# A change to a kernel

A Trainium2 kernel in raw Bass. Each change is traced through the code before it is run; then its result is given, and at the end why.

## The inputs

From the reference program:

~~~python
D_MODEL = 1024
BATCH = 1
SEQ = 512
DEPTH = 1
DEC_BATCH = 8
DEC_SEQ = 1
PAST_LEN = 4096
PAGE_SIZE = 128
SSM_GROUP_CH = 16
SSM_GROUPS = 24
SSM_DIM = SSM_GROUPS * SSM_GROUP_CH
SSM_STATE = 64
N_HEADS = 8
HEAD_DIM = 64
KV_HEADS = 2
ATTN_DIM = N_HEADS * HEAD_DIM
KV_DIM = KV_HEADS * HEAD_DIM
CMP_BLOCK = 32
CMP_HIDDEN = 64
SEL_BLOCK = 64
N_SELECT = 8
WINDOW = 512
QUERY_BLOCK = 128
FORCE_BONUS = 1e4
CONV_DIM = 384
CONV_WIDTH = 3
N_EXPERT_GROUPS = 4
EXPERTS_PER_GROUP = 4
N_EXPERTS = N_EXPERT_GROUPS * EXPERTS_PER_GROUP
TOP_K = 2
D_FF_EXPERT = 256
RMS_EPS = 1e-6
N_IN = SSM_DIM + ATTN_DIM + 6 * KV_DIM + 3 * N_HEADS + 3 * CONV_DIM + 3 * D_MODEL
kernel_name = "hybrid_s5_nsa_shortconv_hiermoe_step"
~~~

The reference program's inputs, by name, type and shape:

~~~text
x_prompt: float32 [1, 512, 1024]
x_sample: float32 [8, 1, 1024]
cache_kv: float32 [1, 320, 128, 4, 2, 64]
page_table: int32 [8, 32]
cache_win: float32 [1, 8, 512, 2, 2, 64]
state_ssm: float32 [1, 8, 24, 64, 2]
state_conv: float32 [1, 8, 2, 384]
norm_attn_g: float32 [1, 1024]
w_in: float32 [1, 1024, 5912]
ssm_a_re: float32 [1, 24, 64]
ssm_a_im: float32 [1, 24, 64]
ssm_log_dt: float32 [1, 24]
ssm_b_re: float32 [1, 24, 64, 16]
ssm_b_im: float32 [1, 24, 64, 16]
ssm_c_re: float32 [1, 24, 16, 64]
ssm_c_im: float32 [1, 24, 16, 64]
ssm_d: float32 [1, 384]
ssm_w_glu: float32 [1, 384, 384]
ssm_b_glu: float32 [1, 384]
cmp_pe: float32 [1, 2, 32, 64]
cmp_w1: float32 [1, 2, 2048, 64]
cmp_w2: float32 [1, 2, 64, 64]
conv_w: float32 [1, 3, 384]
w_br_ssm: float32 [1, 384, 1024]
w_br_attn: float32 [1, 512, 1024]
w_br_conv: float32 [1, 384, 1024]
w_out: float32 [1, 1024, 1024]
norm_ffn_g: float32 [1, 1024]
w_router_group: float32 [1, 1024, 4]
b_router_group: float32 [1, 4]
w_router_expert: float32 [1, 1024, 16]
b_router_expert: float32 [1, 16]
moe_w_gate: float32 [1, 16, 1024, 256]
moe_w_up: float32 [1, 16, 1024, 256]
moe_w_down: float32 [1, 16, 256, 1024]
norm_final_g: float32 [1024]
~~~

## The kernel

This version passes the check below. Parts that the changes do not touch are left out, as marked.

~~~python
from contextlib import ExitStack
import numpy as np
import concourse.bass as bass
from concourse import mybir
from concourse.alu_op_type import AluOpType as ALU
F32 = mybir.dt.float32
F32R = mybir.dt.float32r
I32 = mybir.dt.int32
U32 = mybir.dt.uint32
ACT = mybir.ActivationFunctionType
AX_X = mybir.AxisListType.X
P = 128
D = 1024
KD = D // P
SEQ = 512
NB = 8
T = SEQ + NB
HALF = T // 2
PAST = 4096
PAGE = 128
PAGES = PAST // PAGE
HD = 64
HEADS = 8
KVH = 2
GRP = HEADS // KVH
CB = 32
NCB = PAST // CB
SELB = 64
WINDOW = 512
SLOTS = 8
SG = 24
SC = 16
ST = SG * SC // P
SN = SG * 64 // P
N_EXP = 16
FF = 256
EPS = 1e-6
TURN = 4096
SIN_SCALE = 6.2831850
HUGE = 1e30
N_POOL = 320
N_STORED = 3
BRANCH_K = (3, 3, 4)
Z_U, Z_Q, Z_KV, Z_CB, Z_CC, Z_CX = 0, 3, 7, 13, 16, 19
NZ = 22
CHUNKS = ((0, HALF), (HALF, T))
def cody_waite(x, bits):
    parts = []
    for _ in range(2):
        m, e = np.frexp(x)
        part = float(np.ldexp(np.round(m * 2.0**bits), e - bits))
        parts.append(part)
        x = x - part
    return parts + [float(x)]
class Chain:
    def __init__(self, engine, sem):
        self.engine, self.sem, self.n = engine, sem, 0
    def __call__(self, ins):
        self.n += 1
        ins.then_inc(self.sem, 1)
        self.engine.wait_ge(self.sem, self.n)
def constants():
# ... lines 63 to 76 left out
    return {
# ... lines 78 to 89 left out
        "iota": np.tile(np.arange(PAGES), (P, 1)),
        "group": np.stack([g, g == 0, g == 1], 1),
        "npos": np.tile(-at, (P, 1)),
        "rank": np.tile([4.0, 3.0, 2.0, 1.0], (P, 1)),
# ... lines 94 to 100 left out
def pack():
    at, n, rows_ = {}, 0, {}
    for name, v in constants().items():
        v = v.reshape(v.shape[0], -1).astype(np.float32)
        at[name], rows_[name] = (n, n + v.shape[1]), v
        n += v.shape[1]
    out = np.zeros((P, n), np.float32)
    for name, (a, b) in at.items():
        out[0:rows_[name].shape[0], a:b] = rows_[name]
    return at, n, out
CST, CST_N, CST_ARRAY = pack()
def build(nc, io):
    ctx = ExitStack()
    with ctx:
        mixers = ExitStack()
        def sb(name, shape, dt=F32, stack=ctx):
            return stack.enter_context(nc.sbuf_tensor(name, shape, dt))
        def sem(name):
            return ctx.enter_context(nc.semaphore(name))
        bank = [ctx.enter_context(nc.psum_tensor(f"bank{i}", [P, 512], F32)) for i in range(8)]
        H = sb("H", [P, KD, T], stack=mixers)
        Z = sb("Z", [P, NZ, T], stack=mixers)
        W_RING = sb("W_RING", [P, 2, KD, P], stack=mixers)
        CMP = sb("CMP", [P, 2, PAGES * 256], stack=mixers)
        X = CMP[:, 1, 0:KD * T].rearrange("p (k t) -> p k t", k=KD)
        WORK = sb("WORK", [P, 12, 512], stack=mixers)
        TWICE = sb("TWICE", [P, 3200], stack=mixers)
        tvec = TWICE[:, 0:SEQ]
        w_glu = TWICE[:, 512:1664].rearrange("p (k n) -> p k n", k=ST)
        BT = TWICE[:, 1664:2432].rearrange("p (c r n) -> p c r n", c=ST, r=2)
        CT = TWICE[:, 2432:3200].rearrange("p (i r n) -> p i r n", i=SN, r=2)
        VC = TWICE[:, 0:1024].rearrange("p (b n) -> p b n", b=NB)
        CB2 = TWICE[:, 1024:2064].rearrange("p (e t) -> p e t", e=2)
        QN = TWICE[0:NB, 2064:2576]
        sm = TWICE[:, 2576:3088]
        AUX = sb("AUX", [P, 4 * T], stack=mixers)
        mixers.close()
        HL = sb("HL", [P, KD, T], F32R)
        GL1 = sb("GL1", [P, 2, KD, FF], F32R)
        sb("gap_z0", [P, 8 * T - 4096])
        AL = [sb(f"AL{j}", [P, 2, T], F32R) for j in range(2)]
# ... lines 142 to 146 left out
        WL = [sb(f"WL{j}", [P, 2, D], F32R) for j in range(2)]
# ... lines 148 to 151 left out
        HH = sb("HH", [P, KD, T], F32R)
# ... lines 153 to 161 left out
        GL, AH = [GL0, GL1], [AH0, AH1]
        GH = [[GH0[:, 0], GH0[:, 1]], [GH1_GATE[:], GH1_UP[:]]]
        WH = [[WH0[:, 0], WH0[:, 1]], [WH1_0[:], WH1_1[:]]]
        def wide(x):
            return x.bitcast(F32)
# ... lines 167 to 211 left out
        WF = WORK[:, :, :].rearrange("p a b -> p (a b)")
        ZF = Z[:, :, :].rearrange("p a b -> p (a b)")
        def cc(name, rows=P):
            a, b = CST[name]
            return cst[0:rows, a:b]
        identity = cc("ident")
        KCT = ZF[:, 20 * T:20 * T + 1024].rearrange("p (b n) -> p b n", b=NB)
        XPT = W_RING[:, :, :, :].rearrange("p w k n -> p w (k n)")
        tmpx = XPT[:, 0].rearrange("p (k s n) -> p k s n", k=2, s=2)
        XP = XPT[:, 1].rearrange("p (k g r b) -> p k g r b", k=2, g=2, r=16)
        VN = WF[:, 0:1024].rearrange("p (b k n) -> p b k n", b=2, k=4)
        Sb = [WF[:, 1024 + 512 * j:1536 + 512 * j] for j in range(2)]
        Ex = [WF[:, 2048 + 512 * j:2560 + 512 * j] for j in range(2)]
        PT = [WF[:, 3072 + 512 * j:3584 + 512 * j] for j in range(2)]
        SCc, PTC, VB, YN = (WF[:, 4096 + 512 * j:4608 + 512 * j] for j in range(4))
        M = WF[:, 0:KD * T].rearrange("p (n t) -> p n t", n=KD)
        KG, VG = (CMP[:, 0, 4096 * j:4096 * (j + 1)] for j in range(2))
        KW, VW = (CMP[:, 1, 4096 * j:4096 * (j + 1)] for j in range(2))
        KVT = [[KG, VG], [KW, VW]]
        LATE = WF[:, KD * T:]
        QR = LATE[:, 0:256].rearrange("p (m d) -> p m d", m=GRP)
        SE = LATE[:, 256:768].rearrange("p (b m n) -> p b m n", b=2, m=GRP)
        O2 = LATE[:, 768:1280].rearrange("p (b m d) -> p b m d", b=2, m=GRP)
        KN = LATE[0:NB, 1280:1792].rearrange("p (s n) -> p s n", s=4)
        rt = LATE[0:104, 0:240].rearrange("p (a j k) -> p a j k", a=12, j=5)
        comb = LATE[0:104, 240:320].rearrange("p (j e) -> p j e", j=5)
        lg = LATE[0:104, 320:420].rearrange("p (j e) -> p j e", j=5)
        stT = TWICE[0:2 * GRP, 1024:1280].rearrange("p (a n) -> p a n", a=2)
        cu = rstd[:]
        HID = W_RING[:, 0, 0:4, :].rearrange("p (b k) n -> p b (k n)", b=2)
        combT = ZF[0:N_EXP, 12 * T:13 * T]
        WB = ZF[:, 20 * T:20 * T + 1024].rearrange("p (s k n) -> p s k n", s=2, k=4)
        SG = AUX[:, 0:2 * T].rearrange("p (s t) -> p s t", s=2)
        BB = AUX[:, 2 * T:4 * T].rearrange("p (s t) -> p s t", s=2)
        GU = [r.rearrange("p (w k f) -> p w k f", w=2, k=KD) for r in (CMP[:, 0, 0:4096], ZF[:, 0:4096])]
        WD = [CMP[:, 0, 4096 + 2048 * j:6144 + 2048 * j].rearrange("p (f n) -> p f n", f=2) for j in range(2)]
        A = [ZF[:, (8 + 2 * j) * T:(10 + 2 * j) * T].rearrange("p (f t) -> p f t", f=2) for j in range(2)]
        PROD = ZF[:, 3 * T:3 * T + 4096]
# ... lines 250 to 312 left out
        x_again, mo_done, mo_ready, win_stored = sem("x_again"), sem("mo_done"), sem("mo_ready"), sem("win_stored")
        lg_done, rx_ready, re_ready, comb_ready, ct_done, ct_ready, comb_stored = (
            sem(n) for n in ("lg_done", "rx_ready", "re_ready", "comb_ready", "ct_done", "ct_ready", "comb_stored"))
        gu_in, wd_in, cb_in = ([sem(f"{n}{j}") for j in range(2)] for n in ("gu_in", "wd_in", "cb_in"))
        gu_done, silu_ready, up_ready, a_ready, dn_done, dn_ready = (
            sem(n) for n in ("gu_done", "silu_ready", "up_ready", "a_ready", "dn_done", "dn_ready"))
        hh_ready, hl_ready, gh_ready, gl_ready, wh_ready, wl_ready, ah_ready, al_ready = (
            sem(n) for n in ("hh_ready", "hl_ready", "gh_ready", "gl_ready", "wh_ready", "wl_ready", "ah_ready",
# ... lines 321 to 333 left out
        def par(k, i=None):
            return spar[:, k, :] if i is None else spar[:, k, i:i + 1]
        beside = [[t for t in (3 + 2 * i, 4 + 2 * i) if t < NZ] for i in range(SN)]
        N_UNITS = 64
        def unit(n):
            return n // 16, n // 8 % 2, n % 8, (n // 16 + 1) * P
        block = ctx.enter_context(nc.Block())
        def load_pages(engine, s, b, first, groups, arrived, later):
            with engine.Fori(0, groups) as i:
                at = [engine.value_load(ptab[0:1, bass.ds(s * PAGES + first + 8 * i + 2 * j, 1)], min_val=0,
                                        max_val=N_POOL - 1) for j in range(4)]
                if later:
                    engine.wait_ge(hid_done, s)
                for j in range(4):
                    engine.dma_start(CMP[:, b, bass.ds((first + 8 * i + 2 * j) * 256, 256)],
                                     io["cmp"][bass.ds(at[j], 1)].rearrange("o p n -> p (o n)")).then_inc(arrived, 16)
        @block.sync
        def _(sp):
# ... lines 352 to 359 left out
            for t in range(NZ):
# ... lines 361 to 368 left out
                if t == 1:
# ... lines 370 to 379 left out
                    sp.dma_start(pt8[:], io["pt8"]).then_inc(cst_in, 16)
            with sp.Fori(1, 4) as i:
                for b in range(2):
                    load_pages(sp, 2 * i + b, b, 0, PAGES // 8, pages_in[b], True)
# ... lines 384 to 390 left out
            def new_row(sem_, dst, s, pos):
                for g in range(KVH):
                    sp.dma_start(dst[SLOTS * g + SLOTS - 1::16, pos * HD:pos * HD + HD],
                                 KN[:, s, g * HD:g * HD + HD]).then_inc(sem_, 16)
# ... lines 395 to 399 left out
            sp.wait_ge(qs_done, 1)
            def merge_loads(br, first):
                nk = BRANCH_K[br]
                with sp.Fori(first, 4) as i:
                    for b in range(2):
                        q = 8 * br + 2 * i + b
                        if br or first:
                            sp.wait_ge(mz_done, q - 1)
                            sp.wait_ge(mb_done, q - 1)
                        sp.dma_start(W_RING[:, b], io["w_m"][bass.ds(q, 1)].rearrange("o p k n -> p (o k) n"))\
                            .then_inc(w_in[b], 16)
                        sp.dma_start(WB[:, b, 0:nk], io[f"w_b{br}"][bass.ds(2 * i + b, 1)]
                                     .rearrange("o p k n -> p (o k) n")).then_inc(wb_in[b], 16)
# ... lines 413 to 431 left out
            for b in range(2):
                sp.wait_ge(mz_done, 23 + b)
                sp.dma_start(W_RING[:, b], io["w_o"][b]).then_inc(w_in[b], 16)
            with sp.Fori(1, 4) as i:
                for b in range(2):
                    sp.wait_ge(mo_done, 2 * i)
# ... lines 438 to 441 left out
            sp.dma_start(WD[1], io["w_d"][1]).then_inc(wd_in[1], 16)
            sp.wait_ge(ct_ready, 2)
            sp.dma_start(io["comb"], combT).then_inc(comb_stored, 16)
            sp.wait_ge(comb_stored, 16)
            def comb_load(b, e):
                sp.dma_start(CB2[:, b, :], io["comb"][bass.ds(e, 1), :].to_broadcast([P, T])).then_inc(cb_in[b], 16)
            comb_load(0, 0)
            comb_load(1, 1)
            with sp.Fori(1, N_EXP // 2) as i:
                for b in range(2):
                    e = 2 * i + b
# ... lines 453 to 465 left out
        def _(pool):
# ... lines 467 to 505 left out
            pool.dma_start(io["o_hlast"], hlast[:]).then_inc(stored, 16)
            with pool.Fori(1, 4) as i:
                for b in range(2):
                    load_pages(pool, 2 * i + b, b, 1, PAGES // 8, odd_pages_in[b], True)
# ... lines 510 to 518 left out
            for br in range(3):
                with pool.Fori(0, 4) as i:
                    for b in range(2):
                        q = 8 * br + 2 * i + b
                        pool.wait_ge(mb_ready, q + 2)
                        out = M[:, bass.ds(2 * i + b, 1), :].rearrange("p o t -> p (o t)")
                        if br == 0:
                            pool.tensor_tensor(out, SG[:, b], BB[:, b], ALU.mult).then_inc(mm_ready, 1)
                        else:
                            pool.tensor_tensor(SG[:, b], SG[:, b], BB[:, b], ALU.mult).then_inc(pool_step, 1)
                            pool.wait_ge(pool_step, step.n + 8 * (br - 1) + 2 * i + b + 1)
                            pool.tensor_tensor(out, out, SG[:, b], ALU.add).then_inc(mm_ready, 1)
            pool.wait_ge(lg_done, 1)
            for k in range(KD):
                pool.wait_ge(hh_ready, k + 1)
                pool.tensor_tensor(HL[:, k, :], H[:, k, :], wide(HH[:, k, :]), ALU.subtract).then_inc(hl_ready, 1)
            with pool.Fori(0, N_EXP // 2) as i:
                for b in range(2):
                    e = 2 * i + b
# ... lines 538 to 549 left out
        def rms_scalar(act, n, src):
            for k in range(KD):
                act.activation(H[:, k, :], src(k), ACT.Square).then_inc(sq_ready, 1)
            act.wait_ge(ms_ready, n + 1)
            for c, (a, b) in enumerate(CHUNKS):
                act.activation(rstd[:, a:b], bank[c][:, 0:HALF], ACT.Sqrt, bias=epsb[:],
                               scale=1.0 / D).then_inc(rms_ready, 1)
        def rms_tensor(pe, n):
            for k in range(KD):
                pe.wait_ge(sq_ready, KD * n + k + 1)
                for c, (a, b) in enumerate(CHUNKS):
                    mm = pe.matmul(bank[c][:, 0:HALF], ones[:], H[:, k, a:b], start=(k == 0), stop=(k == KD - 1))
            mm.then_inc(ms_ready, 1)
        def rms_vector(dve, step, n, src, dst):
            dve.wait_ge(rms_ready, 2 * (n + 1))
            step(dve.reciprocal(rstd[:], rstd[:]))
            for k in range(KD):
                dve.scalar_tensor_tensor(dst(k), src(k), gains[:, n, k:k + 1], rstd[:], ALU.mult,
                                         ALU.mult).then_inc(norm_ready, 1)
        @block.scalar
        def _(act):
# ... lines 571 to 573 left out
            def z_copy(t):
                act.wait_ge(z_done, t + 1)
                for c, (a, b) in enumerate(CHUNKS):
                    mm = act.activation(Z[:, t, a:b], bank[2 * (t % 2) + c][:, 0:HALF], ACT.Copy,
                                        scale=HD**-0.5 if Z_Q <= t < Z_KV else 1.0)
                mm.then_inc(z_ready, 1)
            def sincos(u, a, s, c, n):
                act.wait_ge(ang_ready, n)
                act.activation(s, u, ACT.Sin, scale=SIN_SCALE).then_inc(trig_ready, 1)
                act.activation(c, a, ACT.Sin, scale=-SIN_SCALE, bias=halfpi[:]).then_inc(trig_ready, 1)
# ... lines 584 to 634 left out
            def pt_copy(n):
                L = unit(n)[3]
                act.wait_ge(t_done, n + 1)
                if n >= 2:
                    act.wait_ge(pv_done, n - 1)
                act.activation(PT[n % 2][:, 0:L], bank[2 + n % 2][:, 0:L], ACT.Copy).then_inc(pt_ready, 1)
            def yt_copy(qt):
                act.wait_ge(yt_done, qt + 1)
                act.activation(Z[:, Z_CC:Z_CC + GRP, qt * P:(qt + 1) * P],
                               bank[7][:, :].rearrange("p (m q) -> p m q", m=GRP), ACT.Copy).then_inc(yt_ready, 1)
            def hid_gelu(smp):
                act.wait_ge(hid_done, smp + 2)
                act.wait_ge(kc_done, smp + 1)
                act.activation(HID[:, smp % 2, :], bank[7][:, 0:2 * NCB], ACT.Gelu_apprx_tanh, bias=cbias[:])\
                    .then_inc(hid_ready, 1)
            def kc_copy(smp):
                act.wait_ge(kc_done, smp + 2)
                act.activation(KCT[:, smp, :], bank[7][:, 2 * NCB:3 * NCB], ACT.Copy).then_inc(kc_ready, 1)
                act.activation(VC[:, smp, :], bank[7][:, 3 * NCB:4 * NCB], ACT.Copy).then_inc(kc_ready, 1)
            for n in range(N_UNITS):
                qt, br, pos, L = unit(n)
                at = n % 16
                act.wait_ge(sb_ready, n + 1)
                if n >= 2:
                    act.wait_ge(t_done, n - 1)
                act.activation(Ex[n % 2][:, 0:L], Sb[n % 2][:, 0:L], ACT.Exp, bias=nmax[:, n:n + 1],
                               accum_out=lsum[:, n:n + 1]).then_inc(e_ready, 1)
                if n >= 1:
                    pt_copy(n - 1)
                if at == 0 and qt:
                    hid_gelu(2 * qt - 1)
                if at == 1 and qt:
                    kc_copy(2 * qt - 1)
                if at == 3 and qt:
                    yt_copy(qt - 1)
                if at == 9:
                    hid_gelu(2 * qt)
                if at == 10:
                    kc_copy(2 * qt)
            pt_copy(N_UNITS - 1)
            hid_gelu(NB - 1)
            kc_copy(NB - 1)
            yt_copy(3)
            act.wait_ge(ss_ready, 1)
            act.activation(sm[0:64, 64:192], sm[0:64, 64:192], ACT.Exp, bias=small[0:64, 0:1],
                           accum_out=small[0:64, 1:2]).then_inc(es_ready, 1)
            act.sem_inc(mz_ready, 1)
            act.sem_inc(mb_ready, 1)
            def merge_copies(br):
                with act.Fori(0, 4) as i:
                    for b in range(2):
                        q = 8 * br + 2 * i + b
                        act.wait_ge(mz_done, q + 1)
                        act.wait_ge(mm_ready, q + 1)
                        for c, (lo, hi_) in enumerate(CHUNKS):
                            mm = act.activation(SG[:, b, lo:hi_], bank[c][:, 0:HALF], ACT.Sigmoid)
                        mm.then_inc(mz_ready, 1)
                        act.wait_ge(mb_done, q + 1)
                        for c, (lo, hi_) in enumerate(CHUNKS):
                            mm = act.activation(BB[:, b, lo:hi_], bank[2 + c][:, 0:HALF], ACT.Copy)
                        mm.then_inc(mb_ready, 1)
            def chunk_exp(n):
                act.wait_ge(se_ready, n + 1)
                act.activation(SE[:, 1 - n].rearrange("p m n -> p (m n)"), SE[:, 1 - n].rearrange("p m n -> p (m n)"),
                               ACT.Exp).then_inc(ex_ready, 1)
            merge_copies(0)
            chunk_exp(0)
            merge_copies(1)
            chunk_exp(1)
            act.wait_ge(w8_ready, 1)
            act.activation(stT[:, 0, :], stT[:, 0, :], ACT.Exp).then_inc(ew_ready, 1)
            merge_copies(2)
            def gu_high(b, uses):
                act.wait_ge(gu_in[b], 16 * uses)
                for w in range(2):
                    act.activation(GH[b][w], GU[b][:, w], ACT.Copy).then_inc(gh_ready, 1)
            act.wait_ge(mm_ready, 26)
            gu_high(0, 1)
            act.wait_ge(mo_ready, KD + 2)
            act.wait_ge(mz_done, 24)
            rms_scalar(act, 1, lambda k: X[:, k, :])
            for k in range(KD):
                act.wait_ge(norm_ready, KD + k + 1)
                act.activation(HH[:, k, :], H[:, k, :], ACT.Copy).then_inc(hh_ready, 1)
            act.wait_ge(rx_ready, 1)
            act.activation(rt[:, 0], rt[:, 0], ACT.Exp).then_inc(re_ready, 1)
            act.wait_ge(rx_ready, 2)
            act.activation(rt[:, 1], rt[:, 1], ACT.Exp).then_inc(re_ready, 1)
            def silu(e, b, f):
                act.wait_ge(gu_done, 2 * e + f + 1)
                if f == 0:
                    act.wait_ge(dn_ready, 8 * e + 1)
                for c, (lo, hi_) in enumerate(CHUNKS):
                    mm = act.activation(A[b][:, f, lo:hi_], bank[4 * ((b + f) % 2) + c][:, 0:HALF], ACT.Silu)
                mm.then_inc(silu_ready, 1)
            def down_high(e, b, uses):
                act.wait_ge(wd_in[b], 16 * uses)
                for f in range(2):
                    act.activation(WH[b][f], WD[b][:, f, :], ACT.Copy).then_inc(wh_ready, 1)
                for f in range(2):
                    act.wait_ge(a_ready, 2 * e + f + 1)
                    act.activation(AH[b][:, f, :], A[b][:, f, :], ACT.Copy).then_inc(ah_ready, 1)
            with act.Fori(0, N_EXP // 2 - 1) as i:
                for b in range(2):
                    silu(2 * i + b, b, 0)
                    gu_high(1 - b, i + 1 + b)
                    silu(2 * i + b, b, 1)
                    down_high(2 * i + b, b, i + 1)
            silu(N_EXP - 2, 0, 0)
            gu_high(1, N_EXP // 2)
            silu(N_EXP - 2, 0, 1)
            down_high(N_EXP - 2, 0, N_EXP // 2)
            silu(N_EXP - 1, 1, 0)
            silu(N_EXP - 1, 1, 1)
            down_high(N_EXP - 1, 1, N_EXP // 2)
            act.wait_ge(dn_ready, 8 * N_EXP + 9)
            rms_scalar(act, 2, lambda k: X[:, k, :])
        @block.vector
        def _(dve):
# ... lines 754 to 776 left out
            def angle(i):
                if i >= 1:
                    dve.wait_ge(trig_ready, 4 + 2 * i)
                step(dve.tensor_scalar(kint, tvec, par(MH, i), None, ALU.mult))
                step(dve.scalar_tensor_tensor(kf, tvec, par(MH, i), kint, ALU.mult, ALU.subtract))
                step(dve.scalar_tensor_tensor(uu, tvec, par(RR, i), kf, ALU.mult, ALU.add))
                step(dve.tensor_scalar(kint, uu, 1.0, None, ALU.mult))
                step(dve.tensor_tensor(uu, uu, kint, ALU.subtract))
                step(dve.scalar_tensor_tensor(au, uu, -1.0, uu, ALU.mult, ALU.max))
                dve.sem_inc(ang_ready, 1)
# ... lines 787 to 806 left out
            for i in range(SN):
# ... lines 808 to 816 left out
                R, I = bank[4][:, :], bank[5][:, :]
# ... lines 818 to 845 left out
            def row(k):
                return spar[:, k, :].unsqueeze(2).broadcast_to([P, SN, NB])
            def madd(dst, terms):
                t0, t1 = stmp[:, 0], stmp[:, 1]
                for n, (k, x, sub) in enumerate(terms):
                    step(dve.tensor_tensor(t0 if n == 0 else t1, x, row(k), ALU.mult))
                    if n:
                        last = n == len(terms) - 1
                        step(dve.tensor_tensor(dst if last else t0, t0, t1, ALU.subtract if sub else ALU.add))
            madd(hlast[:, :, 0, 1:], [(ABR, h0[:, :, 0], 0), (ABI, h0[:, :, 1], 1),
                                      (CR, RIs[:, :, 0], 0), (CI, RIs[:, :, 1], 1)])
# ... lines 857 to 878 left out
            for g in range(KVH):
                def of_g(x):
                    return x.rearrange("p (a g c) -> p a g c", g=KVH, c=16)[:, :, g, :]
                step(dve.tensor_tensor(of_g(SCc), bank[6 if g == 0 else 1][:, 0:256]
                                       .rearrange("p (a c) -> p a c", c=16), of_g(cc("bias_p")), ALU.add))
            step(dve.tensor_reduce(cmax[:], sc3, AX_X, ALU.max))
# ... lines 885 to 894 left out
            def combine(qt):
# ... lines 896 to 908 left out
                def weighted(out, o, b):
                    step(dve.tensor_tensor(out.rearrange("p (h d) -> p h d", d=HD),
                                           o.rearrange("p (h d) -> p h d", d=HD),
                                           wts[:, b].unsqueeze(2).broadcast_to([P, HEADS, HD]), ALU.mult))
                dve.wait_ge(oc_done, qt + 1)
                if qt:
                    dve.wait_ge(yt_done, qt)
                else:
                    dve.wait_ge(ptc_done, 1)
                weighted(YN, bank[6][:, :], 0)
# ... lines 919 to 999 left out
            for n, br in enumerate((1, 0)):
                if br:
                    dve.wait_ge(kn_in_w, 64)
                    dve.wait_ge(qs_done, 1)
                else:
                    dve.wait_ge(kn_in, 64)
                K, V = (x.rearrange("p (n d) -> p n d", d=HD) for x in KVT[br])
                for m in range(GRP):
                    step(dve.tensor_tensor(P3, K, QR[:, m].unsqueeze(1).broadcast_to([P, SELB, HD]), ALU.mult))
                    step(dve.tensor_reduce(SE[:, br, m, :], P3, AX_X, ALU.add))
                    step(dve.scalar_tensor_tensor(SE[:, br, m, :], cc("dist_w") if br else dsel, -2.0**-(m + 1),
                                                  SE[:, br, m, :], ALU.mult, ALU.add))
                step(dve.tensor_reduce(stat[:, 0, GRP * br:GRP * br + GRP], SE[:, br], AX_X, ALU.max))
# ... lines 1013 to 1024 left out
            def per_group(x):
                return x.unsqueeze(2).broadcast_to([8, 16, SLOTS])
            step(dve.tensor_reduce(stW[:, 0], by_group[0], AX_X, ALU.max))
            step(dve.tensor_tensor(by_group[0], by_group[0], per_group(stW[:, 0]), ALU.subtract))
            dve.sem_inc(w8_ready, 1)
            dve.wait_ge(ew_ready, 1)
            step(dve.tensor_tensor(stT[:, 1], stT[:, 1], stT[:, 0], ALU.mult))
            step(dve.tensor_reduce(stW[:, 1], by_group[1], AX_X, ALU.add))
            step(dve.tensor_scalar(stW[:, 1], stW[:, 1], 1.0, None, ALU.max))
            step(dve.reciprocal(stW[:, 2], stW[:, 1]))
            step(dve.tensor_tensor(by_group[0], by_group[0], per_group(stW[:, 2]), ALU.mult))
            dve.sem_inc(wn_ready, 1)
            dve.wait_ge(wn_done, 1)
            step(dve.tensor_copy(wn[:], bank[6][:, 256:264]))
            o2v = O2.rearrange("p b m d -> p (b m) d")
            step(dve.tensor_tensor(o2v, o2v, wn[:].unsqueeze(2).broadcast_to([P, 8, HD]), ALU.mult))
            dve.sem_inc(o2_scaled, 1)
            dve.wait_ge(ot_done, 1)
            for g in range(KVH):
                r = slice(g * HD, g * HD + HD)
                step(dve.tensor_tensor(ya[r, 0], bank[5][r, P:P + 64].rearrange("p (b h) -> p h b", h=HEADS)
                                       [:, GRP * g:GRP * g + GRP, :], gbc[r, 0], ALU.mult))
            step(dve.tensor_tensor(ya[:, 1:3].rearrange("p a m b -> p (a m b)"), bank[7][:, 64:128],
                                   gbc[:, 1:3].rearrange("p a m b -> p (a m b)"), ALU.mult))
            step(dve.tensor_tensor(ya[:, 0], ya[:, 0], ya[:, 1], ALU.add))
            step(dve.tensor_tensor(Z[:, Z_CC:Z_CC + GRP, SEQ:T], ya[:, 0], ya[:, 2], ALU.add))
            dve.sem_inc(ya_ready, 1)
            dve.sem_inc(mo_ready, 2)
            dve.wait_ge(x_again, 48)
            with dve.Fori(0, 4) as i:
                for b in range(2):
                    dve.wait_ge(mo_done, 2 * i + b + 1)
                    for c, (lo, hi_) in enumerate(CHUNKS):
                        x = X[:, bass.ds(2 * i + b, 1), lo:hi_].rearrange("p o t -> p (o t)")
                        mm = dve.tensor_tensor(x, x, bank[2 * b + c][:, 0:HALF], ALU.add)
                    mm.then_inc(mo_ready, 1)
            def gu_low(e, b):
                for w in range(2):
                    dve.wait_ge(gh_ready, 2 * e + w + 1)
                    dve.tensor_tensor(GL[b][:, w], GU[b][:, w], wide(GH[b][w]), ALU.subtract).then_inc(gl_ready, 1)
            gu_low(0, 0)
            dve.wait_ge(mo_ready, KD + 2)
            dve.wait_ge(ms_ready, 2)
            rms_vector(dve, step, 1, lambda k: X[:, k, :], lambda k: H[:, k, :])
            dve.wait_ge(lg_done, 1)
            step(dve.tensor_copy(lg, bank[4][0:104, 0:100].rearrange("p (j e) -> p j e", j=5)))
            s5 = [small[0:104, 192 + 5 * j:197 + 5 * j] for j in range(12)]
            def over4(x):
                return x.unsqueeze(2).broadcast_to([104, 5, 4])
            def first_max(x, top, oh):
                step(dve.tensor_reduce(top, x, AX_X, ALU.max))
                step(dve.tensor_tensor(oh, x, over4(top), ALU.is_equal))
                step(dve.tensor_tensor(oh, oh, cc("rank", 104).unsqueeze(1).broadcast_to([104, 5, 4]), ALU.mult))
                step(dve.tensor_reduce(s5[11], oh, AX_X, ALU.max))
                step(dve.tensor_tensor(oh, oh, over4(s5[11]), ALU.is_equal))
            e_g, e_4, oh_g, oh_1, oh_2, le4, c4 = (rt[:, j] for j in range(7))
            t16 = rt[:, 8:12].rearrange("p a j k -> p (a j k)").rearrange("p (j g k) -> p j g k", j=5, g=4)
            c16 = comb.rearrange("p j (g k) -> p j g k", g=4)
            l16 = lg[:, :, 4:20].rearrange("p j (g k) -> p j g k", g=4)
            first_max(lg[:, :, 0:4], s5[0], oh_g)
            step(dve.tensor_tensor(e_g, lg[:, :, 0:4], over4(s5[0]), ALU.subtract))
            dve.sem_inc(rx_ready, 1)
            for j in range(5):
                step(dve.tensor_tensor(t16[:, j], l16[:, j], oh_g[:, j].unsqueeze(2).broadcast_to([104, 4, 4]),
                                       ALU.mult))
            for j in range(5):
                step(dve.tensor_reduce(le4[:, j], t16[:, j].rearrange("p g k -> p k g"), AX_X, ALU.add))
            step(dve.tensor_reduce(s5[1], le4, AX_X, ALU.max))
            step(dve.tensor_tensor(e_4, le4, over4(s5[1]), ALU.subtract))
            dve.sem_inc(rx_ready, 1)
            dve.wait_ge(re_ready, 1)
            step(dve.tensor_reduce(s5[2], e_g, AX_X, ALU.add))
            step(dve.reciprocal(s5[2], s5[2]))
            dve.wait_ge(re_ready, 2)
            first_max(e_4, s5[3], oh_1)
            step(dve.scalar_tensor_tensor(e_4, oh_1, -2.0, e_4, ALU.mult, ALU.add))
            first_max(e_4, s5[4], oh_2)
            step(dve.tensor_tensor(s5[5], s5[3], s5[4], ALU.add))
            step(dve.reciprocal(s5[5], s5[5]))
            step(dve.tensor_tensor(s5[5], s5[5], s5[2], ALU.mult))
            step(dve.tensor_tensor(s5[3], s5[3], s5[5], ALU.mult))
            step(dve.tensor_tensor(s5[4], s5[4], s5[5], ALU.mult))
            step(dve.tensor_tensor(oh_1, oh_1, over4(s5[3]), ALU.mult))
            step(dve.tensor_tensor(oh_2, oh_2, over4(s5[4]), ALU.mult))
            step(dve.tensor_tensor(c4, oh_1, oh_2, ALU.add))
            for j in range(5):
                step(dve.tensor_tensor(c16[:, j], oh_g[:, j].unsqueeze(2).broadcast_to([104, 4, 4]),
                                       c4[:, j].unsqueeze(1).broadcast_to([104, 4, 4]), ALU.mult))
            dve.sem_inc(comb_ready, 1)
            dve.wait_ge(ct_done, 1)
            step(dve.tensor_copy(combT[:, 0:416], bank[5][0:N_EXP, 0:416]))
            dve.sem_inc(ct_ready, 1)
            step(dve.tensor_copy(combT[:, 416:T], bank[6][0:N_EXP, 0:104]))
            dve.sem_inc(ct_ready, 1)
            dve.sem_inc(dn_ready, KD + 1)
            def up_mul(e, b, last=False):
                for f in range(2):
                    dve.wait_ge(silu_ready, 2 * e + f + 1)
                    for c, (lo, hi_) in enumerate(CHUNKS):
                        a = A[b][:, f, lo:hi_]
                        mm = dve.tensor_tensor(a, a, bank[4 * ((b + f) % 2) + 2 + c][:, 0:HALF], ALU.mult)
                    mm.then_inc(up_ready, 1)
                    if f == 0 and not last:
                        gu_low(e + 1, 1 - b)
            def add_down(e, b):
                with dve.Fori(0, 4) as n:
                    for j in range(2):
                        dve.wait_ge(dn_done, 8 * e + 2 * n + j + 1)
                        for c, (lo, hi_) in enumerate(CHUNKS):
                            x = X[:, bass.ds(2 * n + j, 1), lo:hi_].rearrange("p o t -> p (o t)")
                            mm = dve.tensor_tensor(x, x, bank[4 * (1 - b) + 2 * j + c][:, 0:HALF], ALU.add)
                        mm.then_inc(dn_ready, 1)
            up_mul(0, 0)
            with dve.Fori(0, N_EXP // 2 - 1) as i:
                for b in range(2):
                    up_mul(2 * i + 1 + b, 1 - b)
                    add_down(2 * i + b, b)
            up_mul(N_EXP - 1, 1, last=True)
            add_down(N_EXP - 2, 0)
            add_down(N_EXP - 1, 1)
            dve.wait_ge(dn_ready, 8 * N_EXP + 9)
            dve.wait_ge(ms_ready, 3)
            rms_vector(dve, step, 2, lambda k: X[:, k, :], lambda k: H[:, k, :])
        @block.tensor
        def _(pe):
            pe.wait_ge(dve_const, 1)
            rms_tensor(pe, 0)
            def z_tile(t):
                if t == 0:
                    pe.wait_ge(rms_ready, 2)
                pe.wait_ge(w_in[t % 2], 16 * (t // 2 + 1))
                if t >= 2:
                    pe.wait_ge(z_ready, t - 1)
                for k in range(KD):
                    if t == 0:
                        pe.wait_ge(norm_ready, k + 1)
                    for c, (a, b) in enumerate(CHUNKS):
# ... lines 1162 to 1164 left out
            def bu(i):
                if i >= 1:
                    pe.wait_ge(v_done, i)
                    pe.wait_ge(ris_ready, i)
                r = slice(32 * (i % 4), 32 * (i % 4) + 32)
                for part in range(2):
                    w = BT[r, i // 4, part, :]
                    pe.matmul(bank[4 + part][:, :], w, Z[r, i // 4, 0:SEQ], start=True, stop=True,
                              tile_position=(32 * (i % 4), 0))
                    mm = pe.matmul(bank[7][:, NB * part:NB * part + NB], w, Z[r, i // 4, SEQ:T], start=True,
                                   stop=True, tile_position=(32 * (i % 4), 0))
                mm.then_inc(bu_ready, 1)
            def y(i):
                r = slice(32 * (i % 4), 32 * (i % 4) + 32)
                pe.wait_ge(h_ready, i + 1)
                if i >= 4:
                    pe.wait_ge(skip_ready, i // 4)
                pe.matmul(bank[6][r, :], CT[:, i, 0, :], hr, start=True, stop=False, tile_position=(0, r.start))
                pe.matmul(bank[6][r, :], CT[:, i, 1, :], hi, start=False, stop=True,
                          tile_position=(0, r.start)).then_inc(y_done, 1)
# ... lines 1185 to 1229 left out
            def hidden(out, rhs):
                for v in range(2):
                    for r in range(16):
                        mm = pe.matmul(out[v * HD:v * HD + HD], w1[:, v, r, :], rhs(v, r), start=(r == 0),
                                       stop=(r == 15), tile_position=(0, v * HD))
                mm.then_inc(hid_done, 1)
            def second(hid, n, kc, vc):
                for g in range(KVH):
                    pe.matmul(vc[0:n, g * HD:g * HD + HD], hid[:, g * n:g * n + n], w2[:, 1, :], start=True, stop=True)
                for g in range(KVH):
                    mm = pe.matmul(kc[g * HD:g * HD + HD, 0:n], w2[:, 0, :], hid[:, g * n:g * n + n], start=True,
                                   stop=True, tile_position=(0, g * HD))
                mm.then_inc(kc_done, 1)
# ... lines 1243 to 1249 left out
            for b in range(2):
                for kt in range(4):
                    mm = pe.transpose(bank[4 + b][:, kt * P:(kt + 1) * P], Z[:, Z_KV + 3 + 2 * b, kt * P:(kt + 1) * P],
                                      identity)
                mm.then_inc(vt_done, 1)
            for qt in range(4):
                mm = pe.transpose(bank[7][:, 24 * qt:24 * qt + 24], Gt[:, qt * P:(qt + 1) * P], identity[0:24, 0:24])
            mm.then_inc(gt_done, 1)
            for qt in range(4):
                for pos in range(HEADS):
                    m, g = divmod(pos, 2)
                    r = slice(g * HD, g * HD + HD)
                    at = (qt * GRP + m) * 16
                    mm = pe.matmul(bank[6 if g == 0 else 1][:, at:at + 16], Z[r, Z_Q + m, qt * P:(qt + 1) * P], kcp[r, :], start=True,
                                   stop=True, tile_position=(g * HD, 0))
            mm.then_inc(sc_done, 1)
            def scores(n):
                qt, br, pos, L = unit(n)
                m, g = divmod(pos, 2)
                r = slice(g * HD, g * HD + HD)
                if n >= 2:
                    pe.wait_ge(sb_ready, n - 1)
                pe.matmul(bank[n % 2][:, 0:L], Z[r, Z_Q + m, qt * P:(qt + 1) * P], Z[r, Z_KV + 2 + 2 * br, 0:L],
                          start=True, stop=True, tile_position=(g * HD, 0)).then_inc(s_done, 1)
            def turn(n):
                L = unit(n)[3]
                pe.wait_ge(e_ready, n + 1)
                if n >= 2:
                    pe.wait_ge(pt_ready, n - 1)
                for k in range(L // P):
                    mm = pe.transpose(bank[2 + n % 2][:, k * P:(k + 1) * P], Ex[n % 2][:, k * P:(k + 1) * P], identity)
                mm.then_inc(t_done, 1)
            def pv(n):
                qt, br, pos, L = unit(n)
                g = pos % 2
                pe.wait_ge(pt_ready, n + 1)
                if n == 0:
                    pe.wait_ge(vt_ready, 2)
                if n % 16 == 0 and qt:
                    pe.wait_ge(y_nat, qt)
                for k in range(L // P):
                    mm = pe.matmul(bank[4 + br][:, pos * HD:pos * HD + HD], PT[n % 2][:, k * P:(k + 1) * P],
                                   VN[:, br, k, g * HD:g * HD + HD], start=(k == 0), stop=(k == L // P - 1))
                mm.then_inc(pv_done, 1)
            def out_c(qt):
                if qt:
                    pe.wait_ge(y_nat, qt)
                pe.matmul(bank[6][:, :], PTC[:, qt * P:(qt + 1) * P], VB, start=True, stop=True).then_inc(oc_done, 1)
            def y_turn(qt):
                pe.wait_ge(y_nat, qt + 1)
                pe.wait_ge(kc_ready, 2 + 4 * (qt + 1))
                for m in range(GRP):
                    mm = pe.transpose(bank[7][:, m * P:(m + 1) * P], YN[:, m * P:(m + 1) * P], identity)
                mm.then_inc(yt_done, 1)
            pe.wait_ge(kc_ready, 2)
# ... lines 1305 to 1307 left out
            for qt in range(4):
                mm = pe.transpose(bank[7][:, qt * P:(qt + 1) * P], SCc[:, qt * P:(qt + 1) * P], identity)
            mm.then_inc(ptc_done, 1)
            pe.wait_ge(ptc_ready, 1)
# ... lines 1312 to 1328 left out
            def second_layer(smp):
                pe.wait_ge(hid_ready, smp + 2)
                second(HID[:, smp % 2], NCB, bank[7][:, 2 * NCB:3 * NCB], bank[7][:, 3 * NCB:4 * NCB])
# ... lines 1332 to 1353 left out
            for m in range(GRP):
                mm = pe.transpose(bank[6][0:NB, m * P:(m + 1) * P], Z[:, Z_Q + m, SEQ:T], identity)
            mm.then_inc(qn_done, 1)
            pe.wait_ge(yt_ready, 4)
            for j in range(4):
                mm = pe.transpose(bank[7][0:NB, j * P:(j + 1) * P], Z[:, Z_KV + 2 + j, SEQ:T], identity)
            mm.then_inc(kn_done, 1)
            pe.wait_ge(qn_ready, 1)
# ... lines 1362 to 1373 left out
            pe.wait_ge(qs_copied, 1)
            pe.transpose(bank[4][0:64, 0:P], sm[:, 0:64], identity).then_inc(st_done, 1)
            pe.wait_ge(p_ready, 1)
            pe.transpose(bank[4][:, 0:64], sm[0:64, 64:192], identity[0:64, 0:64])
            pe.matmul(bank[5][0:16, 0:P], cc("sum_g", 64), sm[0:64, 64:192], start=True, stop=True)\
                .then_inc(imp_done, 1)
# ... lines 1380 to 1387 left out
            def merge(br, y0):
                nk = BRANCH_K[br]
                with pe.Fori(0, 4) as i:
                    for b in range(2):
                        q = 8 * br + 2 * i + b
# ... lines 1393 to 1404 left out
                                               start=(k == 0), stop=(k == nk - 1))
                        mm.then_inc(mb_done, 1)
            merge(0, Z_U)
            merge(1, Z_CB)
            pe.wait_ge(o2_ready, 2)
            for a in range(2):
                mm = pe.transpose(bank[6][0:8, a * P:(a + 1) * P], stat[:, a, :], identity)
            mm.then_inc(stt_done, 1)
            pe.wait_ge(wn_ready, 1)
            pe.transpose(bank[6][:, 256:264], stT[:, 0, :], identity[0:8, 0:8]).then_inc(wn_done, 1)
            pe.wait_ge(o2_scaled, 1)
            for br in range(2):
                for m in range(GRP):
                    for g in range(KVH):
                        at = 64 + (GRP * br + m) * NB
                        mm = pe.matmul(bank[7][g * HD:g * HD + HD, at:at + NB], O2[:, br, m, :],
                                       cc("sel_g").rearrange("p (g b) -> p g b", g=KVH)[:, g, :], start=True, stop=True,
                                       tile_position=(0, g * HD))
            mm.then_inc(ot_done, 1)
            pe.wait_ge(ya_ready, 1)
            merge(2, Z_CC)
            pe.wait_ge(mm_ready, 26)
            pe.wait_ge(mb_ready, 25)
            with pe.Fori(0, 4) as i:
                for b in range(2):
                    pe.wait_ge(w_in[b], 16 * (NZ // 2 + 12 + i + 1))
                    pe.wait_ge(mo_ready, 2 * i + b + 1)
                    for k in range(KD):
                        for c, (lo, hi_) in enumerate(CHUNKS):
                            mm = pe.matmul(bank[2 * b + c][:, 0:HALF], W_RING[:, b, k, :], M[:, k, lo:hi_],
                                           start=(k == 0), stop=(k == KD - 1))
                    mm.then_inc(mo_done, 1)
            pe.wait_ge(mo_ready, KD + 2)
            rms_tensor(pe, 1)
            pe.wait_ge(x_again, 48)
            pe.wait_ge(norm_ready, 2 * KD)
            for j in range(5):
                out = bank[4][0:104, 20 * j:20 * j + 20]
                pe.matmul(out, ones[0:1, 0:104], rb[:], start=True, stop=False)
                for k in range(KD):
                    mm = pe.matmul(out, H[:, k, 104 * j:104 * j + 104], rw[:, k, :], start=False, stop=(k == KD - 1))
            mm.then_inc(lg_done, 1)
            pe.wait_ge(comb_ready, 1)
            for j in range(5):
                out = bank[5][0:N_EXP, 104 * j:104 * j + 104] if j < 4 else bank[6][0:N_EXP, 0:104]
                mm = pe.transpose(out, comb[:, j, :], identity[0:104, 0:104])
            mm.then_inc(ct_done, 1)
            pe.wait_ge(ct_ready, 2)
            def gate_up(e, b):
                pe.wait_ge(gl_ready, 2 * e + 2)
                for f in range(2):
                    if f == 1:
                        pe.wait_ge(dn_ready, 8 * e + 1)
                    elif not (isinstance(e, int) and e == 0):
                        pe.wait_ge(up_ready, 2 * e)
                    for w in range(2):
                        for k in range(KD):
                            if isinstance(e, int) and e == f == w == 0:
                                pe.wait_ge(hl_ready, k + 1)
                            high, low = (x[:, k, f * P:(f + 1) * P] for x in (GH[b][w], GL[b][:, w]))
                            for j, (wt, h) in enumerate(((high, HH), (high, HL), (low, HH))):
                                for c, (lo, hi_) in enumerate(CHUNKS):
                                    mm = pe.matmul(bank[4 * ((b + f) % 2) + 2 * w + c][:, 0:HALF], wt,
                                                   h[:, k, lo:hi_], start=(k == j == 0),
                                                   stop=(k == KD - 1 and j == 2))
                    mm.then_inc(gu_done, 1)
            def down(e, b):
                pe.wait_ge(wl_ready, 2 * e + 2)
                pe.wait_ge(al_ready, 2 * e + 2)
                for n in range(KD):
                    if n >= 2:
                        pe.wait_ge(dn_ready, 8 * e + n - 1 + 9)
                    for f in range(2):
                        high, low = (x[:, n * P:(n + 1) * P] for x in (WH[b][f], WL[b][:, f]))
                        for j, (wt, a) in enumerate(((high, AH[b]), (high, AL[b]), (low, AH[b]))):
                            for c, (lo, hi_) in enumerate(CHUNKS):
                                mm = pe.matmul(bank[4 * (1 - b) + 2 * (n % 2) + c][:, 0:HALF], wt,
                                               a[:, f, lo:hi_], start=(f == j == 0), stop=(f == 1 and j == 2))
                    mm.then_inc(dn_done, 1)
            gate_up(0, 0)
            with pe.Fori(0, N_EXP // 2 - 1) as i:
                gate_up(2 * i + 1, 1)
                pe.wait_ge(up_ready, 4 * i + 3)
                down(2 * i, 0)
                gate_up(2 * i + 2, 0)
                pe.wait_ge(up_ready, 4 * i + 5)
                down(2 * i + 1, 1)
            gate_up(N_EXP - 1, 1)
            pe.wait_ge(up_ready, 2 * N_EXP - 1)
            down(N_EXP - 2, 0)
            pe.wait_ge(up_ready, 2 * N_EXP)
            down(N_EXP - 1, 1)
            rms_tensor(pe, 2)
def tiles(w):
    k, n = w.shape
    return w.reshape(k // P, P, n // P, P).transpose(2, 1, 0, 3)
def rows(v):
    return np.moveaxis(v.reshape(*v.shape[:-1], v.shape[-1] // P, P), -1, 0)
def lay_out(i):
    x = np.concatenate([i["x_prompt"][0], i["x_sample"][:, 0]])
    w = i["w_in"][0]
    qcols = [384 + h * HD + d for j in range(GRP) for h in (j, j + GRP) for d in range(HD)]
    cols = np.concatenate([np.arange(0, 384), qcols, np.arange(896, 1664), np.arange(1688, 2840)])
    BT = np.zeros((ST, 4, 2, SC, 2, 2, 64), np.float32)
    CT = np.zeros((SN, 2, 64, 2, 2, SC), np.float32)
    for part, (b, c) in enumerate((("ssm_b_re", "ssm_c_re"), ("ssm_b_im", "ssm_c_im"))):
        b, c = i[b][0].reshape(ST, 4, 2, 64, SC), i[c][0].reshape(SN, 2, SC, 64)
        for g in range(2):
            BT[:, :, g, :, part, g, :] = b[:, :, g].transpose(0, 1, 3, 2)
            CT[:, g, :, part, g, :] = c[:, g].transpose(0, 2, 1)
    def state(v):
        return v.reshape(SN, 2, 64).transpose(1, 2, 0).reshape(P, SN)
    ldt = np.repeat(i["ssm_log_dt"][0], 64)
    return {
        "xT": x.T.reshape(KD, P, T).transpose(1, 0, 2),
        "gains": rows(np.stack([i["norm_attn_g"][0], i["norm_ffn_g"][0], i["norm_final_g"]])),
        "w_z": tiles(w[:, cols]),
        "w_gates": w[:, 1664:1688].reshape(KD, P, 24).transpose(1, 0, 2),
        "prm": np.stack([state(i["ssm_a_re"][0]), state(i["ssm_a_im"][0]), state(ldt)], 1),
        "BT": BT.transpose(1, 2, 3, 0, 4, 5, 6).reshape(P, ST, 2, P),
        "CT": CT.transpose(1, 2, 0, 3, 4, 5).reshape(P, SN, 2, 32),
        "h0": i["state_ssm"][0].reshape(NB, SN, 2, 64, 2).transpose(2, 3, 1, 4, 0).reshape(P, SN, 2, NB),
        "sdb": rows(np.stack([i["ssm_d"][0], i["ssm_b_glu"][0]])),
# ... lines 1528 to 1549 left out
        "b_r": np.concatenate([i["b_router_group"][0], i["b_router_expert"][0]])[None],
        "w_gu": np.stack([i["moe_w_gate"][0], i["moe_w_up"][0]], 1).reshape(N_EXP, 2, KD, P, FF)
        .transpose(0, 3, 1, 2, 4),
        "w_d": i["moe_w_down"][0].reshape(N_EXP, 2, P, D).transpose(0, 2, 1, 3),
        "cprev": i["state_conv"][0].reshape(NB, 2, ST, P).transpose(3, 2, 1, 0),
    }
OUTS = {
# ... lines 1557 to 1562 left out
def give_back(r):
    kv = r["o_kvT"].reshape(6, KVH, HD, T)
    hl = r["o_hlast"].reshape(2, 64, SN, 2, NB + 1).transpose(4, 2, 0, 1, 3).reshape(NB + 1, SG, 64, 2)
    cl = r["o_clast"].transpose(3, 2, 1, 0).reshape(NB + 1, 2, SG * SC)
    kv_rows = kv[:4].transpose(3, 0, 1, 2)
    y = r["o_yT"].transpose(2, 1, 0).reshape(T, D)
    win_p = kv[4:].transpose(3, 0, 1, 2)
    win_s = r["o_win"].reshape(2, NB, KVH, WINDOW, HD).transpose(1, 3, 0, 2, 4)
    return tuple(np.ascontiguousarray(a) for a in (
        y[None, :SEQ], y[SEQ:, None], kv_rows[None, None, :SEQ], kv_rows[None, SEQ:, None], win_p[None, None, :SEQ],
        win_s[None], hl[None, :1], hl[None, 1:], cl[None, :1], cl[None, 1:]))
def kernel(**inputs):
    import concourse.bacc as bacc
    from concourse.bass_utils import run_bass_kernel_spmd
    arrays = {k: np.ascontiguousarray(v) for k, v in lay_out({k: np.asarray(v) for k, v in inputs.items()}).items()}
    nc = bacc.Bacc("TRN2", target_bir_lowering=False, num_devices=1)
    io = {k: nc.dram_tensor("in_" + k, v.shape, mybir.dt.from_np(v.dtype), kind="ExternalInput").ap()
          for k, v in arrays.items()}
    io |= {k: nc.dram_tensor(k, s, F32, kind="ExternalOutput").ap() for k, s in OUTS.items()}
    io["comb"] = nc.dram_tensor("comb", (N_EXP, T), F32, kind="Internal").ap()
    build(nc, io)
    r = run_bass_kernel_spmd(nc, [{"in_" + k: v for k, v in arrays.items()}], core_ids=[0]).results[0]
    return give_back(r)
~~~

## The check

Each version is built for the chip and then run in the instruction-level simulator with its race detector on. The run must end, and the outputs must be finite and agree with the reference within bounds. A version can fail by a data race, a semaphore race, a deadlock, NaN or inf, wrong values, a read of memory that it has not written, or a refusal by the build. The simulator fills memory that was never written with NaN and refuses most reads of bytes that still belong to an earlier tile. The race detector takes semaphore waits and drains, with what follows from them, as order. Queue order serves between TensorE's matmuls and transposes, except in the row-tile case below; on another engine it does not order a compute instruction's write after an earlier compute instruction's read, whatever the distance. It also counts as data races, when nothing orders them, two engines on one PSUM bank and 32-partition quadrant, reads included; two matmuls from different row tiles of one tiling mode into one bank and quadrant; and two Pool instructions in which different Q7 cores both read or both write the same 16 partitions, the cores being counted from each operand's start partition. A wait on an engine's compute instruction covers its earlier compute instructions. Most reads of SBUF or PSUM bytes last written under another tensor's name are refused, padding included.

## Change 1, to the kernel above

~~~diff
--- before.py
+++ after.py
@@ -680,8 +680,8 @@
                            accum_out=small[0:64, 1:2]).then_inc(es_ready, 1)
             act.sem_inc(mz_ready, 1)
             act.sem_inc(mb_ready, 1)
-            def merge_copies(br):
-                with act.Fori(0, 4) as i:
+            def merge_copies(br, first=0, last=4):
+                with act.Fori(first, last) as i:
                     for b in range(2):
                         q = 8 * br + 2 * i + b
                         act.wait_ge(mz_done, q + 1)
@@ -697,10 +697,12 @@
                 act.wait_ge(se_ready, n + 1)
                 act.activation(SE[:, 1 - n].rearrange("p m n -> p (m n)"), SE[:, 1 - n].rearrange("p m n -> p (m n)"),
                                ACT.Exp).then_inc(ex_ready, 1)
-            merge_copies(0)
+            merge_copies(0, 0, 2)
             chunk_exp(0)
-            merge_copies(1)
+            merge_copies(0, 2, 4)
+            merge_copies(1, 0, 2)
             chunk_exp(1)
+            merge_copies(1, 2, 4)
             act.wait_ge(w8_ready, 1)
             act.activation(stT[:, 0, :], stT[:, 0, :], ACT.Exp).then_inc(ew_ready, 1)
             merge_copies(2)
@@ -1112,9 +1114,9 @@
                                        c4[:, j].unsqueeze(1).broadcast_to([104, 4, 4]), ALU.mult))
             dve.sem_inc(comb_ready, 1)
             dve.wait_ge(ct_done, 1)
-            step(dve.tensor_copy(combT[:, 0:416], bank[5][0:N_EXP, 0:416]))
+            step(dve.tensor_copy(combT[:, 0:416], bank[0][0:N_EXP, 0:416]))
             dve.sem_inc(ct_ready, 1)
-            step(dve.tensor_copy(combT[:, 416:T], bank[6][0:N_EXP, 0:104]))
+            step(dve.tensor_copy(combT[:, 416:T], bank[1][0:N_EXP, 0:104]))
             dve.sem_inc(ct_ready, 1)
             dve.sem_inc(dn_ready, KD + 1)
             def up_mul(e, b, last=False):
@@ -1444,12 +1446,6 @@
                 for k in range(KD):
                     mm = pe.matmul(out, H[:, k, 104 * j:104 * j + 104], rw[:, k, :], start=False, stop=(k == KD - 1))
             mm.then_inc(lg_done, 1)
-            pe.wait_ge(comb_ready, 1)
-            for j in range(5):
-                out = bank[5][0:N_EXP, 104 * j:104 * j + 104] if j < 4 else bank[6][0:N_EXP, 0:104]
-                mm = pe.transpose(out, comb[:, j, :], identity[0:104, 0:104])
-            mm.then_inc(ct_done, 1)
-            pe.wait_ge(ct_ready, 2)
             def gate_up(e, b):
                 pe.wait_ge(gl_ready, 2 * e + 2)
                 for f in range(2):
@@ -1482,6 +1478,12 @@
                                                a[:, f, lo:hi_], start=(f == j == 0), stop=(f == 1 and j == 2))
                     mm.then_inc(dn_done, 1)
             gate_up(0, 0)
+            pe.wait_ge(silu_ready, 1)
+            pe.wait_ge(comb_ready, 1)
+            for j in range(5):
+                out = bank[0][0:N_EXP, 104 * j:104 * j + 104] if j < 4 else bank[1][0:N_EXP, 0:104]
+                mm = pe.transpose(out, comb[:, j, :], identity[0:104, 0:104])
+            mm.then_inc(ct_done, 1)
             with pe.Fori(0, N_EXP // 2 - 1) as i:
                 gate_up(2 * i + 1, 1)
                 pe.wait_ge(up_ready, 4 * i + 3)
~~~

### Trace

1. The diff, hunk by hunk.
   - ACT: `merge_copies(br, first=0, last=4)` takes loop bounds. It touches SG, BB, banks 0 to 3, `mz_done`, `mm_ready`, `mb_done`, `mz_ready` and `mb_ready`.
   - ACT: `chunk_exp(0)` moves between the halves of branch 0, and `chunk_exp(1)` between the halves of branch 1. They touch SE, `se_ready` and `ex_ready`.
   - DVE: the combT copies read bank 0 and bank 1 instead of banks 5 and 6, on partitions 0 to 15, columns 0:416 and 0:104.
   - PE: the block `wait comb_ready`, five transposes, `ct_done`, `wait ct_ready 2` leaves its place after the router logits.
   - PE: after `gate_up(0, 0)` come `wait silu_ready 1`, `wait comb_ready 1`, five transposes into banks 0 and 1, and the `ct_done` increment. The `ct_ready` wait is gone.

2. Split merge loops. With `q = 8 * br + 2 * i + b`, the call (0,0,2) gives q = 0,1,2,3 and (0,2,4) gives 4,5,6,7. Branch 1 gives 8 to 11, then 12 to 15, and branch 2 is unchanged at 16 to 23. The waits are `mz_done >= q+1`, `mm_ready >= q+1` and `mb_done >= q+1`, as before. Each q increments `mz_ready` and `mb_ready` once, and the two initial `sem_inc` lines stay. Totals: 1 + 24 = 25 for `mb_ready`, which matches PE's later `pe.wait_ge(mb_ready, 25)`. Counts close.

3. Moved exponentials. Could the earlier `chunk_exp(0)` touch SE before DVE has written it? It first does `act.wait_ge(se_ready, n + 1)`, which orders it after DVE's scores. `n=0` addresses `SE[:, 1]`, the part DVE fills in the pass `br=1`, so the slice is right. It runs in place on ACT, and `ex_ready` is raised on the instruction itself. SE lies in LATE, past `KD * T` of WF, so it does not overlap M, which Pool writes during the merge. The data order closes.

4. Could ACT waiting in `chunk_exp(0)` after q = 3 starve something that DVE needs for `se_ready`? DVE waits for `kn_in_w` 64 and `qs_done`. The SP lines that issue those row loads relative to `merge_loads` are partly left out, as is the body of merge, so this cannot be settled from print. It stays an open possibility of an earlier cycle.

5. New bank use. `gate_up(0, 0)` with b = 0 writes `bank[4 * ((b + f) % 2) + 2 * w + c]`: f = 0 gives banks 0 to 3, f = 1 gives banks 4 to 7. The transposes reuse banks 0 and 1, the gate result of f = 0. Its reader is `silu(0, 0, 0)`, reading `bank[0 + c]`, and `silu_ready >= 1` comes after both chunks. Banks 2 and 3 hold the up result and are not overwritten. A bank conflict with silu is closed by `pe.wait_ge(silu_ready, 1)`.

6. Next writer of banks 0 and 1. `gate_up(1, 1)` has f = 0 in banks 4 to 7 and f = 1 in banks 0 to 3. The f = 1 part waits for `dn_ready >= 8*1 + 1 = 9`. DVE's `sem_inc(dn_ready, KD + 1)` gives 9 and follows both combT copies, each passed through `step`, which waits for its completion. So the removed `ct_ready` wait is replaced for those banks.

7. Bank 4 holds router logits that DVE copies into lg. In `gate_up(0, 0)` the f = 1 matmuls write bank 4, and the old order came through `comb_ready`. The f = 1 branch has `pe.wait_ge(dn_ready, 8 * e + 1)`, which for e = 0 asks for `dn_ready >= 1`. That would order bank 4, but it raises the question of who supplies the 1.

8. Suppliers of `dn_ready`. In the printed DVE stream they are `dve.sem_inc(dn_ready, KD + 1)`, worth 9, and `add_down`, worth 8 per expert. The final wait `8 * N_EXP + 9` = 137 equals 9 + 16*8 = 137. These two sources account for the whole count, so an unseen increment would have no place in it. `add_down(0, 0)` lies later in DVE's program than the `sem_inc`.

9. The `sem_inc` in order on DVE: `dve.sem_inc(comb_ready, 1)`, then `dve.wait_ge(ct_done, 1)`, copy, `sem_inc(ct_ready)`, copy, `sem_inc(ct_ready)`, then `dve.sem_inc(dn_ready, KD + 1)`. So `dn_ready` stays 0 until `ct_done` reaches 1.

10. The source of `ct_done` is PE's last transpose, now placed after the whole of `gate_up(0, 0)`. Running PE: the logits raise `lg_done` to 1. `gate_up(0, 0)` waits for `gl_ready >= 2`, met by the earlier `gu_low(0, 0)`. For f = 0 it waits for `hl_ready` 1 to 8, met by Pool after `lg_done`; it fills banks 0 to 3 and `gu_done` becomes 1. For f = 1 it waits for `dn_ready >= 1`. The value is 0 and PE stops here, before the `ct_done` block.

11. Could another engine free it? DVE passes the router work, since ACT supplies `re_ready` 1 and 2, raises `comb_ready` and stops on `ct_done >= 1`. ACT in `silu(0, 0, 0)` passes `gu_done >= 1`, then meets `if f == 0: act.wait_ge(dn_ready, 8 * e + 1)`, again 1, and stops. SP stops on `ct_ready >= 2`. PE waits for DVE and DVE waits for PE. ACT's wait is a second cycle: the new `silu_ready >= 1` wait also needs `dn_ready` first. No timing alters this.

12. Before the change, PE raised `ct_done` ahead of `gate_up(0, 0)`, so `dn_ready` reached 9 in time. The cycle is therefore created by the move and not by an existing count.

13. Legality of the moved transposes. The comb slice is 104 partitions by 16, the output is [16, 104] F32, and four of them take 416 columns of the 512 in bank 0. The fifth takes 104 columns of bank 1. DVE's read slices match in shape and partitions. No build rule is broken.

14. Weighing. The cycle `dn_ready` / `ct_done` between PE and DVE is certain on every schedule. The possibility in step 4 is also a hang and comes earlier if real. No unordered access was found in the part that executes before the stop. The forecast is a deadlock, met at the f = 1 half of `gate_up(0, 0)` at the latest.

Verdict before the run: it deadlocks (chance of passing: 2 in 100).

### Result

The version deadlocked.

~~~text
DeadlockException: Deadlock detected!
simulate(): machine quiescent with 43 timeline(s) still parked — deadlock:
  core 0 I-1067: parked on SemWait { wait: SyncWait { sync_type: semaphore, id: 214, ant_name: Some("ct_ready"), wait_mode: sem_ge_imm, wait_value: Some(2), wait_reg: None }, receive_overhead_ns: 0 }
  core 0 I-2762: parked on SemWait { wait: SyncWait { sync_type: semaphore, id: 227, ant_name: Some("dn_ready"), wait_mode: sem_ge_reg, wait_value: None, wait_reg: Some("Activation_tmp_2759") }, receive_overhead_ns: 8 }
  core 0 I-4551: parked on SemWait { wait: SyncWait { sync_type: semaphore, id: 213, ant_name: Some("ct_done"), wait_mode: sem_ge_imm, wait_value: Some(1), wait_reg: None }, receive_overhead_ns: 7 }
  core 0 I-7105: parked on SemWait { wait: SyncWait { sync_type: semaphore, id: 227, ant_name: Some("dn_ready"), wait_mode: sem_ge_imm, wait_value: Some(1), wait_reg: None }, receive_overhead_ns: 29 }
[cut]
~~~

## Trying a fix

Steps 10 and 11 found this fault: I-7105 is the f = 1 wait for `dn_ready` 1, I-4551 the `ct_done` wait, and I-2762 likely the `silu` wait. A repair must supply that 1 once `lg` is copied, before `ct_done`; this one leaves 8 for after the `combT` copies.

~~~diff
--- before.py
+++ after.py
@@ -740,4 +740,5 @@
                 for b in range(2):
                     silu(2 * i + b, b, 0)
+                    act.wait_ge(ct_ready, 2)
                     gu_high(1 - b, i + 1 + b)
                     silu(2 * i + b, b, 1)
@@ -1071,4 +1072,5 @@
             dve.wait_ge(lg_done, 1)
             step(dve.tensor_copy(lg, bank[4][0:104, 0:100].rearrange("p (j e) -> p j e", j=5)))
+            dve.sem_inc(dn_ready, 1)
             s5 = [small[0:104, 192 + 5 * j:197 + 5 * j] for j in range(12)]
             def over4(x):
@@ -1119,5 +1121,5 @@
             step(dve.tensor_copy(combT[:, 416:T], bank[1][0:N_EXP, 0:104]))
             dve.sem_inc(ct_ready, 1)
-            dve.sem_inc(dn_ready, KD + 1)
+            dve.sem_inc(dn_ready, KD)
             def up_mul(e, b, last=False):
                 for f in range(2):
~~~

Bank 4 is free once `lg` is copied, so `gate_up(0, 0)` and the first `silu` can finish and the transposes follow. The total stays 9, so `gate_up(1, 1)` still waits for both copies. The early count could let ACT write `GH1_GATE`, `GH1_UP` or `WH0` over `comb`, whose placement is partly left out; the new `ct_ready` wait after the first `silu` keeps that order and adds no cycle. An unseen wait on `dn_ready` is the remaining risk. Chance of passing: 87 in 100.

The patched version passed the check.

The run confirms that the early `dn_ready` increment of 1 breaks the cycle; the patched version was not run on a chip. The added `act.wait_ge(ct_ready, 2)` rests on a guess at left-out placements and was not tested alone. It gives up overlap of ACT's `gu_high(1, 1)` with the transposes. "A repair must supply that 1" is too strong: transposes into banks 5 and 6, between the f halves and without the `silu_ready` wait, would also raise `ct_done` in time.

## Why change 1 failed

The deciding rule comes from the code: an increment placed behind a wait cannot supply what that wait needs. Before the change, PE raised `ct_done` ahead of the whole expert code, and its own wait for both combT copies kept that code behind them. A chip would hang too (not run); the Trainium skill's page on debugging hangs lists unsatisfiable semaphore waits as a cause.

The trace in hindsight. The forecast was right. Steps 9 to 11 decided it, and they hold. Recounting gives 8 * 0 + 1 = 1, 8 * 1 + 1 = 9, 9 + 16 * 8 = 137 and 1 + 24 = 25, all as written. Step 4 rested on left-out lines and left an earlier hang open; the result settles it, since DVE is parked at `ct_done` and ACT at `dn_ready`, both beyond the split merge loops. Step 6 closes the reuse of banks 0 and 1 by `dn_ready` 9, and this also holds in the patched version: the count is 1 after the logits copy and reaches 9 after both combT copies.

To carry over. When a block that raises a semaphore is moved past a call on the same engine, list every wait inside that call and check whether its supplier stands behind a wait on the moved increment. If the supplier is then moved earlier, check again which wait still guards each reused bank and each reused range of SBUF.
